# A change to a kernel

A Trainium2 kernel in Tile. Each change is traced through the code before it is run; then its result is given, and at the end why.

## The inputs

From the reference program:

~~~python
D_MODEL = 2048
BATCH = 1
SEQ = 256
DEPTH = 1
N_META = 16
BLOCK_Q = 128
D_MIX = D_MODEL
D_ATTN = D_MIX // 2
D_CONV = D_MIX - D_ATTN
ATTN_HEAD_DIM = 128
N_ATTN_HEADS = D_ATTN // ATTN_HEAD_DIM
CONV_GROUP_DIM = 128
N_CONV_GROUPS = D_CONV // CONV_GROUP_DIM
GROUP_DIM = 128
N_GROUPS = D_MIX // GROUP_DIM
CONV_WIDTH = 3
D_FF = -(-8 * D_MODEL // (3 * 256)) * 256
D_IN = 3 * D_ATTN + 3 * D_CONV + N_ATTN_HEADS
EPS = 1e-6
NEG = -1e30
GRID_W = 64
CTX_LEN = 256
MLA_HEADS = 8
MLA_NOPE = 128
MLA_ROPE = 64
MLA_V = 128
MLA_Q_RANK = 512
MLA_KV_RANK = 512
MLA_SCALE = (MLA_NOPE + MLA_ROPE) ** -0.5
ROPE_BASE = 10000.0
NA_HEADS = 4
NA_HEAD_DIM = 128
NA_KH = 8
NA_KW = 16
NA_SCALE = NA_HEAD_DIM ** -0.5
FN_GROUPS = 4
FN_CH = 128
MLA_WIDTH = MLA_HEADS * MLA_V
NA_WIDTH = NA_HEADS * NA_HEAD_DIM
FN_WIDTH = FN_GROUPS * FN_CH
MIX_WIDTH = MLA_WIDTH + NA_WIDTH + FN_WIDTH
IN_SPLITS = (MLA_Q_RANK, MLA_KV_RANK, MLA_ROPE, NA_WIDTH, NA_WIDTH, NA_WIDTH, FN_WIDTH)
def setup_inputs(seed=0):
    out = dict(first_inputs(seed))
    for name, value in second_inputs(seed + 1).items():
        if name != "x":
            out[name + "_2"] = value
    return out
def setup_inputs(seed=0):
    import zlib
    import numpy as np
    out = dict(_drawn_inputs(seed))
    spreads = {}
    factors = {'out_gain': 3.505,
     'norm_ffn': 4.808,
     'final_norm': 2.731,
     'g_attn_2': 8.0,
     'g_ffn_2': 4.315,
     'g_q_2': 8.0,
     'g_kv_2': 8.0,
     'na_rpb_2': 8.0,
     'conv_b_2': 4.97,
     'g_final_2': 2.781}
    for name, (base, spread) in spreads.items():
        noise = np.random.default_rng([zlib.crc32(name.encode()), seed]).standard_normal(out[name].shape)
        drawn = base * np.exp(spread * noise) if base else spread * noise
        out[name] = __import__('jax').numpy.asarray(drawn.astype(out[name].dtype))
    for name, factor in factors.items():
        out[name] = (out[name] * factor).astype(out[name].dtype)
    return out
~~~

## The kernel

This version passes the check below. Parts that the changes do not touch are left out, as marked.

~~~python
from contextlib import ExitStack
import numpy as np
import concourse.bacc as bacc
import concourse.bass as bass
import concourse.tile as tile
from concourse import mybir
from concourse.bass_utils import run_bass_kernel_spmd
F32 = mybir.dt.float32
F32R = mybir.dt.float32r
AF = mybir.ActivationFunctionType
ALU = mybir.AluOpType
AX = mybir.AxisListType
P = 128
D = 2048
KT = 16
S = 256
NM = 16
TX = S + NM
FF = 44
EPS = 1e-6
NEG = -1e30
NAS = 128 ** -0.5
MLAS = 192 ** -0.5
THIRDS = [(0, 16), (16, 30), (30, 44)]
MOD_PER_NS = 0.27e-3
LN_EXP = "natural_log_exp_and_others"
U = 8
BUFS = {
    "m0": 1, "m1": 1, "m2": 1, "m3": 1, "m4": 1, "m5": 1, "n4": 3, "s2a": 2, "s2b": 2, "s1a": 2, "s1b": 2,
    "s1c": 5, "gr": 2, "gv": 1, "gt": 1, "kr": 1, "nm": 2, "ll": 2, "mx": 2, "ca": 1, "cb": 1, "cc": 1,
}
PHASES = {"w1": 130, "w2": 264, "w3": 122, "w4": 264}
COLS = {}
def _cols():
    o = 0
    for name, n in (
        ("norm_mix", 16), ("out_gain", 16), ("norm_ffn", 16), ("final_norm", 16), ("g_attn", 16),
        ("g_ffn", 16), ("g_final", 16), ("g_q", 4), ("g_kv", 4), ("conv_w", 24), ("conv_w_2", 264),
        ("conv_b_2", 88), ("b_mod", 96), ("b_f", 1),
    ):
        COLS[name] = o
        o += n
    return o
NCOLS = _cols()
class Meter:
    def __init__(self, engine, cost):
        self.engine, self.cost, self.t = engine, cost, 0.0
    def __getattr__(self, name):
        f = getattr(self.engine, name)
        def call(*args, **kw):
            self.t += self.cost(name, args, kw)
            return f(*args, **kw)
        return call
def _free(ap):
    n = 1
    for x in ap.shape[1:]:
        n *= x
    return n
def _dve_cost(name, args, kw):
    out = args[0] if args else kw["out"]
    if name == "memset":
        return 0.0
    n = _free(args[1]) if name == "tensor_reduce" else _free(out)
    return 65 + n / (1.92 if name == "tensor_scalar" else 0.96)
def _pe_cost(name, args, kw):
    rhs = kw.get("rhs", args[1] if len(args) > 1 else None)
    n = _free(rhs)
    if name == "transpose":
        return 110.0
    if rhs.dtype == F32R:
        return 213.0 if n < 256 else 2 + n / 2.4
    return 8 + 4 * n / 2.4
class Stream:
    RAW = 4
    BUFS = 4
    LOOK = 3
    def __init__(self, nc, vector, ctx, tc, drams, hook):
# ... lines 78 to 80 left out
        self.raw_pool = ctx.enter_context(tc.tile_pool(name="wraw", bufs=self.RAW))
        self.w_pool = ctx.enter_context(tc.tile_pool(name="wsplit", bufs=self.BUFS))
# ... lines 83 to 87 left out
        self.raw = {}
        self.units = {}
    def load(self, n):
        while self.loaded < min(n, len(self.drams)):
            name, c = self.drams[self.loaded]
            t = self.raw_pool.tile([P, U, P], F32, tag="raw", name="raw")
            self.nc.sync.dma_start(out=t, in_=self.dr[name][c])
            self.raw[self.loaded] = t
            self.loaded += 1
    def prep(self, u):
        while self.prepped <= min(u, len(self.drams) - 1):
            v = self.prepped
            self.load(v + 1)
            src = self.raw.pop(v)
            wh = self.w_pool.tile([P, U, P], F32R, tag="wh", name="wh")
            wl = self.w_pool.tile([P, U, P], F32R, tag="wl", name="wl")
            self.nc.scalar.copy(wh, src)
            self.vector.tensor_tensor(wl, src, wh.bitcast(F32), op=ALU.subtract)
            self.units[v] = (wh, wl)
            self.units.pop(v - self.BUFS, None)
            self.load(v + 1 + self.RAW)
            self.prepped += 1
            self.hook()
    def take(self, key, look=None):
        u, i = divmod(self.pos, U)
        self.order[self.drams[u][0]].append(key)
        self.prep(u + (self.LOOK if look is None else look))
        self.pos += 1
        wh, wl = self.units[u]
        return wh, wl, i
    def pad(self):
        while self.pos % U:
            self.order[self.drams[self.pos // U][0]].append(None)
            self.pos += 1
def body(tc, d, ctx):
    nc = tc.nc
    V, A, T, G = Meter(nc.vector, _dve_cost), nc.scalar, Meter(nc.tensor, _pe_cost), nc.gpsimd
    const = ctx.enter_context(tc.tile_pool(name="const", bufs=1))
    big = ctx.enter_context(tc.tile_pool(name="big", bufs=1))
    scr = ctx.enter_context(tc.tile_pool(name="scr", bufs=1))
    pp = ctx.enter_context(tc.tile_pool(name="pp", bufs=3, space=bass.MemoryType.PSUM))
    ps2 = ctx.enter_context(tc.tile_pool(name="ps2", bufs=2, space=bass.MemoryType.PSUM))
    ps1 = ctx.enter_context(tc.tile_pool(name="ps1", bufs=1, space=bass.MemoryType.PSUM))
    tasks = []
    def tick():
        for g in list(tasks):
            try:
                next(g)
            except StopIteration:
                tasks.remove(g)
    def go(g):
        if next(g, tasks) is not tasks:
            tasks.append(g)
    def drain_until(act, k):
        while k not in act.done:
            tick()
    def drain():
        while tasks:
            tick()
    def pj():
        return pp.tile([P, 512], F32, tag="pj", name="pj")
    def st(shape, tag, dt=F32):
        return scr.tile(shape, dt, tag=tag, name=tag, bufs=BUFS[tag])
    MODW = 1024
# ... lines 152 to 156 left out
    modx = const.tile([P, 2, 96], F32, name="modx")
    modc = const.tile([P, 2, 32], F32, name="modc")
# ... lines 159 to 173 left out
    def mod_load():
        i = mod["i"]
        while mod["ld"] < min(i + 3, len(mod_list)) and mod_list[mod["ld"]][:2] == mod_list[i][:2]:
            mod_load_one()
# ... lines 178 to 203 left out
    def mod_one():
        next(mod["gen"], None)
    def hook():
        tick()
        V.t = max(V.t, T.t - 3000)
        if mod["on"] and mod["i"] < len(mod_list):
            while V.t + 1000 < T.t and mod["i"] < len(mod_list) and mod["n"] < (T.t - mod["t0"]) * MOD_PER_NS:
                t = V.t
                mod_one()
                if V.t == t:
                    break
                mod["n"] += 1
    ws = Stream(nc, V, ctx, tc, d, hook)
    cols = const.tile([P, NCOLS], F32, name="cols")
    A.preload_act_table_set(LN_EXP)
    nc.sync.dma_start(out=cols, in_=d["cols"])
    resid = const.tile([P, KT, TX], F32, name="resid")
    xr = resid[:, :, NM:TX]
    for g in range(4):
        nc.sync.dma_start(out=resid[:, 4 * g:4 * g + 4, :], in_=d["xT"][:, 4 * g:4 * g + 4, :])
        ws.load(g + 1)
    ident = const.tile([P, P], F32, name="ident")
    nc.sync.dma_start(out=ident, in_=d["ident"])
    ones = const.tile([P, P], F32, name="ones")
    V.memset(ones, 1.0)
    def col(name, i, n=1):
        o = COLS[name] + i
        return cols[:, o:o + n]
    class Act:
        def __init__(self, parts):
            self.parts = parts
            self.t = []
            self.done = set()
            for tl, n in parts:
                self.t += [(tl, i) for i in range(n)]
        def h(self, k, a=None, b=None):
            tl, i = self.t[k]
            return tl[:, i, 0, a:b]
        def l(self, k, a=None, b=None):
            tl, i = self.t[k]
            return tl[:, i, 1, a:b]
    def slots_a(n):
        return Act([
            (big.tile([P, 8, 2, n], F32R, tag="A1", name="A1"), 8),
            (big.tile([P, 4, 2, n], F32R, tag="A2a", name="A2a"), 4),
            (big.tile([P, 4, 2, n], F32R, tag="A2b", name="A2b"), 4),
        ])
    def slots_b(n):
        return Act([
            (big.tile([P, 8, 2, n], F32R, tag="B1", name="B1"), 8),
            (big.tile([P, 8, 2, n], F32R, tag="B2", name="B2"), 8),
        ])
    def split_from(act, k, src):
        h = act.h(k)
        A.copy(h, src)
        V.tensor_tensor(act.l(k), src, h.bitcast(F32), op=ALU.subtract)
        act.done.add(k)
    def mm3(out, tk, act, k, a, b, start, stop):
        wh, wl, i = tk
        assert k in act.done
        T.matmul(out, lhsT=wh[:, i, :], rhs=act.h(k, a, b), start=start, stop=False)
        T.matmul(out, lhsT=wh[:, i, :], rhs=act.l(k, a, b), start=False, stop=False)
        T.matmul(out, lhsT=wl[:, i, :], rhs=act.h(k, a, b), start=False, stop=stop)
    def proj(keys, act, ks, a, b, mid=None):
        pss = [pj() if i < 3 else ps2.tile([P, 512], F32, tag="S", name="S") for i in range(len(keys))]
        for n, k in enumerate(ks):
            for (w, c), ps in zip(keys, pss):
                mm3(ps[:, :b - a], ws.take((w, k, c)), act, k, a, b, n == 0, n == len(ks) - 1)
            if mid is not None:
                mid(n)
        return pss
    def proj_nat(w, act, nk, toks, c0, look=None, taken=None):
        pss = [pj() for _ in toks]
        for k in range(nk):
            if taken is None:
                tk = [ws.take((w, k, c0 + c)) for c in range(4)]
            else:
                tk = taken[k]
            wh, wl, i = tk[0]
            assert i % 4 == 0
            for t, ps in zip(toks, pss):
                xh, xl = act.h(k, P * t, P * t + P), act.l(k, P * t, P * t + P)
                T.matmul(ps, lhsT=xh, rhs=wh[:, i:i + 4, :], start=k == 0, stop=False)
                T.matmul(ps, lhsT=xh, rhs=wl[:, i:i + 4, :], start=False, stop=False)
                T.matmul(ps, lhsT=xl, rhs=wh[:, i:i + 4, :], start=False, stop=k == nk - 1)
        return pss
    def po(shape=(P, 512)):
        return ps1.tile(list(shape), F32, tag="po", name="po")
    def rsqrt(v, out):
        t = st([P, v.shape[-1]], "gt")
        A.activation(out, v, AF.Ln)
        A.activation(out, out, AF.Exp, scale=-0.5)
        A.activation(t, out, AF.Square)
        V.scalar_tensor_tensor(out=t, in0=t, scalar=-0.5, in1=v, op0=ALU.mult, op1=ALU.mult)
        V.scalar_tensor_tensor(out=out, in0=t, scalar=1.5, in1=out, op0=ALU.add, op1=ALU.mult)
    def rstd_of(ps, n, out):
        v = st([P, out.shape[-1]], "gv")
        V.tensor_scalar(v, ps, 1.0 / n, EPS, op0=ALU.mult, op1=ALU.add)
        rsqrt(v, out)
    h1 = slots_b(TX)
    acc = const.tile([P, 512], F32, name="acc")
    accs = st([P, TX], "s2b")
    def x_prep(k):
        g = col("norm_mix", k)
        h = h1.h(k)
        A.activation(h, resid[:, k, :], AF.Copy, scale=g)
        V.scalar_tensor_tensor(
            out=h1.l(k), in0=resid[:, k, :], scalar=g, in1=h.bitcast(F32), op0=ALU.mult, op1=ALU.subtract
        )
        h1.done.add(k)
        x = resid[:, k, :]
        if k == 0:
            G.tensor_tensor(acc[:, :TX], x, x, op=ALU.mult)
        elif k < 10:
            sq = st([P, TX], "s1c")
            G.tensor_tensor(sq, x, x, op=ALU.mult)
            G.tensor_tensor(acc[:, :TX], acc[:, :TX], sq, op=ALU.add)
        elif k == 10:
            A.activation(accs, x, AF.Square)
        else:
            sq = st([P, TX], "s1b")
            A.activation(sq, x, AF.Square)
            V.tensor_tensor(accs, accs, sq, op=ALU.add)
    rstds = st([P, 2, TX], "kr")
    rstd, rstd_sq = rstds[:, 0, :], rstds[:, 1, :]
    def x_stat():
        ps = po()
        T.matmul(ps[:, :TX], lhsT=ones, rhs=accs, start=True, stop=False)
        T.matmul(ps[:, :TX], lhsT=ones, rhs=acc[:, :TX], start=False, stop=True)
        rstd_of(ps[:, :TX], D, rstd)
        A.activation(rstd_sq, rstd, AF.Square)
    for k in range(KT):
        x_prep(k)
        if k in (0, 2, 5):
            ws.prep(ws.prepped)
    masks = st([P, 144 + TX], "cc")
    nc.sync.dma_start(out=masks, in_=d["masks"])
    mask0, mask1 = masks[:, 0:144], masks[:, 144:]
    sel = st([8, 8 * P], "ca")
    nc.sync.dma_start(out=sel, in_=d["sel"])
    csums = st([8, 2, 256 + TX], "cb")
    csum = [csums[:, 0, :], csums[:, 1, :]]
    V.memset(csums[:, :, 0:256], 0.0)
    y1 = slots_a(S)
    ALLK = list(range(KT))
    cs_box = {}
    def f_evac(ps):
        ft = st([8, 3, TX], "n4")
        fw = st([8, 2, TX], "n4")
        z, t, s = (ft[:, i, :] for i in range(3))
        w, q = fw[:, 0, :], fw[:, 1, :]
        V.tensor_tensor(z, ps[0:8, :TX], rstd[0:8, :], op=ALU.mult)
        V.tensor_scalar(z, z, col("b_f", 0)[0:8], None, op0=ALU.add)
        yield
        A.activation(t, z, AF.Abs)
        A.activation(t, t, AF.Tanh, scale=0.5)
        A.preload_act_table_set(LN_EXP)
        yield
        V.tensor_scalar(s, t, 3.0, None, op0=ALU.add)
        V.reciprocal(s, s)
        V.tensor_scalar(t, t, -1.0, 1.0, op0=ALU.mult, op1=ALU.add)
        V.tensor_tensor(s, s, t, op=ALU.mult)
        V.tensor_tensor(w, s, s, op=ALU.mult)
# ... lines 367 to 370 left out
        V.scalar_tensor_tensor(out=q, in0=q, scalar=1.0, in1=s, op0=ALU.add, op1=ALU.mult)
        V.tensor_scalar(z, z, 0.0, None, op0=ALU.min)
# ... lines 373 to 384 left out
    def gnorm(z, sq, j):
        yield
        yield
        yield
        ps = po()
        T.matmul(ps[:, :S], lhsT=ones, rhs=sq, start=True, stop=True)
        r = st([P, S], "gr")
        rstd_of(ps[:, :S], P, r)
        yield
        V.scalar_tensor_tensor(out=z, in0=z, scalar=col("out_gain", j), in1=r, op0=ALU.mult, op1=ALU.mult)
        split_from(y1, j, z)
    def attn1(h, q, hd):
        while "t" not in cs_box:
            yield
        for _ in range(4 if h == 0 else 2):
# ... lines 400 to 403 left out
        for i, n in ((0, 144), (1, TX)):
            ps = ps2.tile([P, 512], F32, tag="S", name="S")
# ... lines 406 to 408 left out
        tv = po()
        T.transpose(tv[:, 0:128], vt[:, 16:144], ident)
        T.transpose(tv[:, 128:256], vt[:, 144:272], ident)
        T.transpose(tv[0:16, 256:384], vt[:, 0:16], ident)
        vn = st([P, 384], "s2a")
        prob = []
        nm = st([P, 2], "nm")
        l = st([P, 2], "ll")
        for i, n in ((0, 144), (1, TX)):
            p = hd[:, 3 * TX:3 * TX + n] if i == 0 else hd[:, 2 * TX:3 * TX]
            V.tensor_tensor_reduce(
                p, sc[i][:, :n], mask0 if i == 0 else mask1, -1.0, -NEG * 10, ALU.add, ALU.min, nm[:, i:i + 1]
            )
            prob.append(p)
        A.copy(vn[:, 0:256], tv[:, 0:256])
        A.copy(vn[0:16, 256:384], tv[0:16, 256:384])
        for i, n in ((0, 144), (1, TX)):
            A.activation(
                prob[i], prob[i], AF.Exp, bias=nm[:, i:i + 1], scale=-1.0, accum_out=l[:, i:i + 1]
            )
        V.reciprocal(l, l)
# ... lines 430 to 433 left out
        t0 = ps2.tile([P, 512], F32, tag="T", name="T0")
        t1 = ps2.tile([P, 512], F32, tag="T", name="T1")
        T.transpose(t0[:, 0:128], prob[0][:, 16:144], ident)
        T.transpose(t0[:, 128:256], prob[1][:, 16:144], ident)
        T.transpose(t0[:, 256:384], prob[1][:, 144:272], ident)
        T.transpose(t1[0:16, 0:128], prob[0][:, 0:16], ident)
        T.transpose(t1[0:16, 128:256], prob[1][:, 0:16], ident)
        ptm = st([P, 512 + 128], "s2b")
        pt, pm = ptm[:, 0:384], ptm[0:16, 384:640]
        A.copy(pt, t0[:, :384])
        V.tensor_copy(pm, t1[0:16, :256])
        yield
        ps = po()
        T.matmul(ps[:, :S], lhsT=vn[:, 0:128], rhs=pt[:, 0:256], start=True, stop=False)
        T.matmul(ps[:, :S], lhsT=vn[0:16, 256:384], rhs=pm, start=False, stop=False)
        T.matmul(ps[:, 128:256], lhsT=vn[:, 128:256], rhs=pt[:, 256:384], start=False, stop=True)
        o = st([P, S], "s1b")
        sq = st([P, S], "s1c")
        A.copy(o, ps[:, :S])
        A.activation(sq, ps[:, :S], AF.Square)
        yield from gnorm(o, sq, h)
    def q_evac(ps):
        q = st([P, S], "s1a")
        V.scalar_tensor_tensor(out=q, in0=ps[:, :S], scalar=NAS, in1=rstd[:, NM:], op0=ALU.mult, op1=ALU.mult)
        return q
    def kv_evac(ps, t):
        V.tensor_tensor(t, ps[:, :TX], rstd, op=ALU.mult)
    def head_tile():
        return st([P, 4 * TX], "n4")
    def first_group():
        pss = [pj() for _ in range(3)]
        keys = [("w_in_f", 0), ("w_in", 0), ("w_in", 8)]
        rng = [(0, TX), (NM, TX), (0, TX)]
        for k in ALLK:
            for (w, c), (a, b), ps in zip(keys, rng, pss):
                mm3(ps[:, :b - a], ws.take((w, k, c)), h1, k, a, b, k == 0, k == KT - 1)
            if k == 13:
                x_stat()
        return pss
    pf, pq, pk = first_group()
    q = q_evac(pq)
    hd = head_tile()
    kv_evac(pk, hd[:, 0:TX])
    go(f_evac(pf))
    mod["on"] = True
    mod["t0"] = T.t
    for h in range(8):
        if h > 0:
            q = q_evac(proj([("w_in", h)], h1, ALLK, NM, TX)[0])
            hd = head_tile()
            kv_evac(proj([("w_in", 8 + h)], h1, ALLK, 0, TX)[0], hd[:, 0:TX])
        kv_evac(proj([("w_in", 16 + h)], h1, ALLK, 0, TX)[0], hd[:, TX:2 * TX])
        go(attn1(h, q, hd))
    def conv_mix(ps, gc, u, y, box, j):
        V.tensor_tensor(u, ps[:, :258], gc, op=ALU.mult)
        V.tensor_tensor(u, u, rstd_sq[:, 14:TX], op=ALU.mult)
        yield
        A.activation(y, u[:, 2:258], AF.Copy, scale=col("conv_w", 16 + j))
        yield
        V.scalar_tensor_tensor(out=y, in0=u[:, 1:257], scalar=col("conv_w", 8 + j), in1=y, op0=ALU.mult, op1=ALU.add)
        V.scalar_tensor_tensor(out=y, in0=u[:, 0:256], scalar=col("conv_w", j), in1=y, op0=ALU.mult, op1=ALU.add)
        V.tensor_tensor(y, y, rstd[:, NM:], op=ALU.mult)
        box.append(y)
    def conv_out(ps, box, j):
        while not box:
            yield
        y = box[0]
        z = st([P, S], "s1b")
        sq = st([P, S], "s1c")
        V.tensor_tensor(z, ps[:, :S], y, op=ALU.mult)
        yield
        A.activation(sq, z, AF.Square)
        yield from gnorm(z, sq, 8 + j)
    for j in range(8):
        ps = proj([("w_in", 32 + j)], h1, ALLK, 14, TX)[0]
        cv = st([P, 3, TX], "n4")
        gc, u, y = cv[:, 0, :258], cv[:, 1, :258], cv[:, 2, :S]
        A.copy(gc, ps[:, :258])
        box = []
        go(conv_mix(proj([("w_in", 40 + j)], h1, ALLK, 14, TX)[0], gc, u, y, box, j))
        go(conv_out(proj([("w_in", 24 + j)], h1, ALLK, NM, TX)[0], box, j))
    ws.pad()
    hf = slots_b(S)
    def acc_add(sq, first):
        if first:
            V.tensor_copy(acc[:, :S], sq)
        else:
            V.tensor_tensor(acc[:, :S], acc[:, :S], sq, op=ALU.add)
    def out1_evac(ps, j):
# ... lines 523 to 525 left out
        h = hf.h(j)
        sq = st([P, S], "s1c")
        A.activation(h, xr[:, j, :], AF.Copy, scale=g)
        A.activation(sq, xr[:, j, :], AF.Square)
        yield
        V.scalar_tensor_tensor(
            out=hf.l(j), in0=xr[:, j, :], scalar=g, in1=h.bitcast(F32), op0=ALU.mult, op1=ALU.subtract
        )
        hf.done.add(j)
        acc_add(sq, j == 0)
    def groups_first(n, first):
        yield list(range(first))
        for j in range(first, n):
            yield [j]
    mod["on"] = False
    for js in groups_first(KT, 5):
        mod["on"] = len(js) == 1
        mid = (lambda n: drain() if n == 14 else None) if len(js) > 1 else None
        pss = proj([("w_out", j) for j in js], y1, ALLK, 0, S, mid)
        for j, ps in zip(js, pss):
            go(out1_evac(ps, j))
    ws.pad()
    rf = st([P, S], "kr")
    def ffn1_stat():
        ps = po()
        T.matmul(ps[:, :S], lhsT=ones, rhs=acc[:, :S], start=True, stop=True)
        rstd_of(ps[:, :S], D, rf)
    def g_evac(ps, g):
        t = g["t"] = st([P, S], "s1b")
        V.tensor_tensor(t, ps[:, :S], rf, op=ALU.mult)
        yield
        A.activation(t, t, AF.Silu)
        yield
        V.tensor_tensor(t, t, rf, op=ALU.mult)
        g["done"] = True
    def u_evac(ps, g, act, i):
        while "done" not in g:
            yield
        g = g["t"]
        V.tensor_tensor(g, ps[:, :S], g, op=ALU.mult)
        yield
        h = act.h(i)
        A.copy(h, g)
        yield
        V.tensor_tensor(act.l(i), g, h.bitcast(F32), op=ALU.subtract)
        act.done.add(i)
    mod["ln"] = False
    act = slots_a(S)
    acc2 = acc
    def down1_evac(ps, j, last):
        V.tensor_tensor(xr[:, j, :], xr[:, j, :], ps[:, :S], op=ALU.add)
        if last:
            yield
            sq = st([P, 512], "s2a")
            A.activation(sq[:, 0:S], xr[:, j, :], AF.Square)
            A.activation(sq[:, S:], xr[:, j, :], AF.Square, scale=col("final_norm", j))
            yield
            if j == 0:
                V.tensor_copy(acc2, sq)
            else:
                V.tensor_tensor(acc2, acc2, sq, op=ALU.add)
    ctx_state = {}
    def mod_finish_a():
        for t, n in ((modx, 96), (modc, 32)):
            V.tensor_tensor(t[:, 0, 0:32], t[:, 0, 0:32], t[:, 1, 0:32], op=ALU.add)
            V.tensor_tensor(t[:, 0, 0:32], t[:, 0, 0:32], col("b_mod", 0, 32), op=ALU.add)
            V.scalar_tensor_tensor(
                out=t[:, 1, 0:16], in0=t[:, 0, 16:32], scalar=1.0, in1=col("g_attn", 0, 16),
                op0=ALU.add, op1=ALU.mult,
            )
    def mod_finish_b():
        V.tensor_tensor(modx[:, 0, 32:96], modx[:, 0, 32:96], modx[:, 1, 32:96], op=ALU.add)
        V.tensor_tensor(modx[:, 0, 32:96], modx[:, 0, 32:96], col("b_mod", 32, 64), op=ALU.add)
        V.scalar_tensor_tensor(
            out=modx[:, 1, 64:80], in0=modx[:, 0, 64:80], scalar=1.0, in1=col("g_ffn", 0, 16),
            op0=ALU.add, op1=ALU.mult,
        )
    def norm_group(src, r, gt, go_, sht, sho, dst, g):
        t = st([P, 4, S], "n4")
        rb = r.unsqueeze(1).to_broadcast([P, 4, S])
        V.tensor_tensor(t, src, rb, op=ALU.mult)
        yield
        for i in range(4):
            k = 4 * g + i
            A.activation(
                t[:, i, :], t[:, i, :], AF.Identity,
                scale=gt[:, go_ + k:go_ + k + 1], bias=sht[:, sho + k:sho + k + 1],
            )
            A.copy(dst.h(k), t[:, i, :])
# ... lines 615 to 619 left out
    def ctx_prep():
        mod_finish_a()
        ca = st([P, 4, S], "n4")
        for g in range(4):
            t = st([P, 4, S], "n4") if g else ca
            G.dma_start(out=t, in_=d["ctxT"][:, 4 * g:4 * g + 4, :])
            A.activation(t, t, AF.Square)
            if g:
                V.tensor_tensor(ca, ca, t, op=ALU.add)
            yield
        V.tensor_tensor(ca[:, 0:2, :], ca[:, 0:2, :], ca[:, 2:4, :], op=ALU.add)
        V.tensor_tensor(ca[:, 0, :], ca[:, 0, :], ca[:, 1, :], op=ALU.add)
        yield
        ps = po()
        T.matmul(ps[:, :S], lhsT=ones, rhs=ca[:, 0, :], start=True, stop=True)
        rc = st([P, S], "gr")
        rstd_of(ps[:, :S], D, rc)
        yield
        ch = slots_b(S)
        ctx_state["h"] = ch
        for g in range(4):
            t = st([P, 4, S], "n4")
            G.dma_start(out=t, in_=d["ctxT"][:, 4 * g:4 * g + 4, :])
            yield
            yield from norm_group(t, rc, modc[:, 1, :], 0, modc[:, 0, :], 0, ch, g)
    first = True
    for ti, (f0, f1) in enumerate(THIRDS):
        act.done.clear()
        lst = [(w, f) for f in range(f0, f1) for w in ("w_gate", "w_up")]
        g = None
        i = 0
        while i < len(lst):
            n = 5 if first else 1
            mid = (lambda n: ffn1_stat() if n == 8 else None) if first else None
            first = False
            keys = lst[i:i + n]
            pss = proj(keys, hf, ALLK, 0, S, mid)
            for (w, f), ps in zip(keys, pss):
                if w == "w_gate":
                    g = {}
                    go(g_evac(ps, g))
                else:
                    go(u_evac(ps, g, act, f - f0))
                if n > 1:
                    drain()
            i += n
        last = ti == 2
        if last:
            while mod["i"] < len(mod_list):
                mod_one()
            A.preload_act_table_set(LN_EXP)
            go(ctx_prep())
        for j in range(KT):
            ps = pj()
            for k in range(f0, f1):
                if k == f1 - 1 and j == 0:
                    drain_until(act, k - f0)
                mm3(ps[:, :S], ws.take(("w_down", k, j)), act, k - f0, 0, S, k == f0, k == f1 - 1)
            go(down1_evac(ps, j, last))
    ws.pad()
    mod_finish_b()
    xh = slots_a(S)
    def x2_norm():
        for _ in range(4):
            yield
        ps = po()
        T.matmul(ps, lhsT=ones, rhs=acc2, start=True, stop=True)
        r1 = st([P, S], "gr")
        r2 = st([P, S], "gr")
        v2 = st([P, S], "s1a")
        V.tensor_copy(v2, ps[:, S:])
        rstd_of(ps[:, :S], D, r1)
        yield
        t = st([P, S], "s1a")
        V.tensor_tensor(t, r1, r1, op=ALU.mult)
        V.tensor_tensor(t, t, v2, op=ALU.mult)
        rstd_of(t, D, r2)
        yield
        for g in range(4):
            for i in range(4):
                k = 4 * g + i
                V.scalar_tensor_tensor(
                    out=xr[:, k, :], in0=xr[:, k, :], scalar=col("final_norm", k), in1=r1,
                    op0=ALU.mult, op1=ALU.mult,
                )
            yield
            yield from norm_group(xr[:, 4 * g:4 * g + 4, :], r2, modx[:, 1, :], 0, modx[:, 0, :], 0, xh, g)
            yield
    kns = [st([P, 2, 512], "m%d" % i) for i in range(2)]
    vns = [st([P, 2, 512], "m%d" % i) for i in (2, 3)]
    kr = st([P, 512], "kr")
    ckvc = st([P, 4, S], "m4")
    def kn(h):
        return kns[h // 2][:, h % 2, :]
    def vn(t):
        return vns[t // 2][:, t % 2, :]
    ch = ctx_state["h"]
    dftl = st([P, 2, 2, S], "ca")
    G.dma_start(out=dftl, in_=d["dftl"])
    cb = st([P, 4, S], "cb")
    rope, wfn = cb[:, 0:2, :], cb[:, 2:4, :].rearrange("p a (b c) -> p (a b) c", c=P)
    G.dma_start(out=rope, in_=d["rope"])
    G.dma_start(out=wfn, in_=d["w_fnet"])
    cc = st([P, 3 * P], "cc")
    perm, dftc = cc[:, 0:P], cc[:, P:]
    G.dma_start(out=perm, in_=d["perm"])
    G.dma_start(out=dftc, in_=d["dftc"])
    tasks.append(x2_norm())
    def lat_norm(src, gain):
        sq = st([P, 4, S], "n4")
        A.activation(sq, src, AF.Square)
        yield
        V.tensor_tensor(sq[:, 0:2, :], sq[:, 0:2, :], sq[:, 2:4, :], op=ALU.add)
# ... lines 733 to 735 left out
        ps = po()
# ... lines 737 to 745 left out
        ps = proj([("kn", c)], ch, ALLK, 0, S)[0]
        A.copy(kn(c)[:, S:], ps[:, :S])
    for c in range(4):
        ps = proj([("ckv", c)], ch, ALLK, 0, S)[0]
        A.copy(ckvc[:, c, :], ps[:, :S])
    ps = proj([("kr", 0)], ch, ALLK, 0, S)[0]
    A.copy(kr[:, S:], ps[:, :S])
    for t, ps in enumerate(proj_nat("vn", ch, KT, (0, 1), 0)):
        A.copy(vn(2 + t), ps)
    go(lat_norm(ckvc, "g_kv"))
    mla_in = big.tile([P, 16, S], F32, tag="B1", name="mla_in")
    qn, fx, cq, ckv = (mla_in[:, 4 * i:4 * i + 4, :] for i in range(4))
    y2b = big.tile([P, 8, 2, S], F32R, tag="B2", name="y2b")
    def y2_split(tl, i, src):
        h = tl[:, i, 0, :]
        A.copy(h, src)
        V.tensor_tensor(tl[:, i, 1, :], src, h.bitcast(F32), op=ALU.subtract)
    def softmax_tail(prob, l):
        V.reciprocal(l, l)
        for i in range(2):
            V.tensor_scalar(prob[i], prob[i], l[:, i:i + 1], None, op0=ALU.mult)
    def pv(prob, vsl, tl, i, gap=2):
        pts = []
        for half in range(2):
            tp = ps2.tile([P, 512], F32, tag="T", name="T0")
# ... lines 771 to 782 left out
        for _ in range(gap):
            yield
        ps = po()
# ... lines 786 to 791 left out
    def na_head(h):
# ... lines 793 to 796 left out
        nm = st([P, 2], "nm")
        l = st([P, 2], "ll")
        prob = []
        for qi in range(2):
            ps = ps2.tile([P, 512], F32, tag="S", name="S")
# ... lines 802 to 810 left out
    def fourier(g):
        x = fx[:, g, :]
        ps = ps2.tile([P, 512], F32, tag="S", name="S")
# ... lines 814 to 818 left out
        ps = pj()
# ... lines 820 to 829 left out
        ps = ps2.tile([P, 512], F32, tag="T", name="T0")
        T.matmul(ps[:, :S], lhsT=wfn[:, g, :], rhs=sp, start=True, stop=True)
        y2_split(y2b, 4 + g, ps[:, :S])
    def seq(*gens):
        for g in gens:
            yield from g
            yield
    for c in range(4):
        ps = proj([("qn", c)], xh, ALLK, 0, S)[0]
        A.activation(qn[:, c, :], ps[:, :S], AF.Copy, scale=NAS)
    for c in range(4):
        ps = proj([("kn", c)], xh, ALLK, 0, S)[0]
        A.copy(kn(c)[:, :S], ps[:, :S])
    for t, ps in enumerate(proj_nat("vn", xh, KT, (0, 1), 0)):
# ... lines 844 to 846 left out
        ps = proj([("ckv", c)], xh, ALLK, 0, S)[0]
# ... lines 848 to 850 left out
        ps = proj([("cq", c)], xh, ALLK, 0, S)[0]
        A.copy(cq[:, c, :], ps[:, :S])
    go(lat_norm(cq, "g_q"))
    def rope_apply(dst, raw):
        ps = po()
        T.matmul(ps[:, :S], lhsT=perm, rhs=raw, start=True, stop=True)
        t = st([P, S], "s1c")
        V.tensor_tensor(t, ps[:, :S], rope[:, 1, :], op=ALU.mult)
        V.tensor_tensor(dst, raw, rope[:, 0, :], op=ALU.mult)
        V.tensor_tensor(dst, dst, t, op=ALU.add)
    ps = proj([("kr", 0)], xh, ALLK, 0, S)[0]
    A.copy(kr[:, :S], ps[:, :S])
    for c in range(4):
        ps = proj([("fx", c)], xh, ALLK, 0, S)[0]
# ... lines 865 to 869 left out
    ckvt = big.tile([P, 4, 2, 512], F32R, tag="A1", name="ckvn")
    cqt = big.tile([P, 4, 2, S], F32R, tag="A2a", name="cqn")
# ... lines 872 to 874 left out
    def half_split(tl, i, a, src):
        h = tl[:, i, 0, a:a + S]
        A.copy(h, src)
        V.tensor_tensor(tl[:, i, 1, a:a + S], src, h.bitcast(F32), op=ALU.subtract)
# ... lines 879 to 890 left out
        for _ in g:
            pass
    vm = [None, None]
    def v_half(g):
        tk = [[ws.take(("uv", k, 4 * g + c), look=2 if k > 1 else None) for c in range(4)] for k in range(4)]
        if g == 0:
            t0 = big.tile([P, 4, 512], F32, tag="A2b", name="vm0")
# ... lines 898 to 910 left out
    def tick_slow():
        for g in list(slow):
            if next(g, slow) is slow:
                slow.remove(g)
    def mla_head(h, q, qr, k):
        e = 64 * (h % 2)
        pr = st([P, 2, 512], "n4")
        mx = st([P, 2], "mx")
        nm = st([P, 2], "nm")
        l = st([P, 2], "ll")
        prob = []
        for qi in range(2):
            ps = ps2.tile([P, 512], F32, tag="S", name="S")
# ... lines 924 to 934 left out
    KQ = list(range(4))
    y2a_box["t"] = big.tile([P, 8, 2, S], F32R, tag="B1", name="y2a")
    qr = None
    v_half(0)
    for h in range(8):
# ... lines 940 to 945 left out
        ps = proj([("uqn", h)], cqn, KQ, 0, S)[0]
        q = st([P, S], "s1a")
        A.copy(q, ps[:, :S])
        ps = proj([("uk", h)], ckvn, KQ, 0, 512)[0]
        k_ = st([P, 512], "s2a")
        V.tensor_copy(k_, ps)
        if h % 2 == 0:
            rope_apply(qr, qr)
        tick_slow()
        slow.append(mla_head(h, q, qr, k_))
    ws.pad()
    y2 = Act([(y2a_box["t"], 8), (y2b, 8)])
    y2.done |= set(range(16))
    K2 = list(range(8, 16)) + list(range(8))
    hf2 = slots_a(S + 2)
    def out2_evac(ps, j):
        V.scalar_tensor_tensor(
            out=xr[:, j, :], in0=ps[:, :S], scalar=modx[:, 0, 32 + j:33 + j], in1=xr[:, j, :],
            op0=ALU.mult, op1=ALU.add,
        )
        yield
        sq = st([P, S], "s1c")
        g = modx[:, 1, 64 + j:65 + j]
        h = hf2.h(j, 0, S)
        A.activation(h, xr[:, j, :], AF.Copy, scale=g)
        A.activation(sq, xr[:, j, :], AF.Square)
        yield
        V.scalar_tensor_tensor(
            out=hf2.l(j, 0, S), in0=xr[:, j, :], scalar=g, in1=h.bitcast(F32), op0=ALU.mult, op1=ALU.subtract
        )
        hf2.done.add(j)
        acc_add(sq, j == 0)
    def shift_cols():
        for (tl, n), k0 in zip(hf2.parts, (0, 8, 12)):
            sh = modx[:, 0, 48 + k0:48 + k0 + n].unsqueeze(2).to_broadcast([P, n, 2])
            A.copy(tl[:, :, 0, S:S + 2], sh)
            V.tensor_tensor(tl[:, :, 1, S:S + 2], sh, tl[:, :, 0, S:S + 2].bitcast(F32), op=ALU.subtract)
    def out2_mid(n):
        if n in (1, 5, 9):
            tick_slow()
        if n == 9:
            assert not slow
    for js in groups_first(KT, 3):
        pss = proj([("w_out2", j) for j in js], y2, K2, 0, S, out2_mid if len(js) > 1 else None)
        if len(js) > 1:
            shift_cols()
        for j, ps in zip(js, pss):
            go(out2_evac(ps, j))
    ws.pad()
    rf2 = st([P, S], "gr")
    def ffn2_stat():
        ps = po()
        T.matmul(ps[:, :S], lhsT=ones, rhs=acc[:, :S], start=True, stop=True)
        rstd_of(ps[:, :S], D, rf2)
    act2 = slots_b(S)
    def conv_evac(ps, c, box):
        u = st([P, S], "s1c")
        s1 = st([P, 1], "nm")
        y = st([P, S], "s1b" if c < FF else "s1a")
        w = [col("conv_w_2", 88 * j + c) for j in range(3)]
        V.tensor_tensor(u, ps[:, :S], rf2, op=ALU.mult)
        A.copy(s1, ps[:, S:S + 1])
        yield
        A.activation(u, u, AF.Identity, bias=s1)
        A.activation(y, u, AF.Identity, scale=w[1], bias=col("conv_b_2", c))
        yield
        V.scalar_tensor_tensor(
            out=y[:, 1:], in0=u[:, 0:S - 1], scalar=w[0], in1=y[:, 1:], op0=ALU.mult, op1=ALU.add
        )
        V.scalar_tensor_tensor(
            out=y[:, :S - 1], in0=u[:, 1:S], scalar=w[2], in1=y[:, :S - 1], op0=ALU.mult, op1=ALU.add
        )
        yield
        if c < FF:
            A.activation(y, y, AF.Silu)
            box["g"] = y
            return
        V.tensor_tensor(y, y, box["g"], op=ALU.mult)
        yield
        i = box["i"]
        h = act2.h(i)
        A.copy(h, y)
        yield
        V.tensor_tensor(act2.l(i), y, h.bitcast(F32), op=ALU.subtract)
        act2.done.add(i)
    first = True
    for ti, (f0, f1) in enumerate(THIRDS):
        act2.done.clear()
        lst = [c for f in range(f0, f1) for c in (f, FF + f)]
        i = 0
        while i < len(lst):
            n = 5 if first else 1
            mid = (lambda n: ffn2_stat() if n == 8 else None) if first else None
            keys = [("w_up2", c) for c in lst[i:i + n]]
            pss = proj(keys, hf2, ALLK, 0, S + 2, mid)
            for (_, c), ps in zip(keys, pss):
                if c < FF:
                    box = {"i": c - f0}
                go(conv_evac(ps, c, box))
                if first:
                    drain()
            first = False
            i += n
        last = ti == 2
        for j in range(KT):
            ps = pj()
            for k in range(f0, f1):
                if k == f1 - 1 and j == 0:
                    drain_until(act2, k - f0)
                mm3(ps[:, :S], ws.take(("w_down2", k, j)), act2, k - f0, 0, S, k == f0, k == f1 - 1)
            V.scalar_tensor_tensor(
                out=xr[:, j, :], in0=ps[:, :S], scalar=modx[:, 0, 80 + j:81 + j], in1=xr[:, j, :],
                op0=ALU.mult, op1=ALU.add,
            )
            if last:
                if j == 0:
                    A.preload_act_table_set(LN_EXP)
                sq = st([P, S], "s1c")
                A.activation(sq, xr[:, j, :], AF.Square)
                acc_add(sq, j == 0)
                A.activation(xr[:, j, :], xr[:, j, :], AF.Copy, scale=col("g_final", j))
    ws.pad()
    ps = po()
    T.matmul(ps[:, :S], lhsT=ones, rhs=acc[:, :S], start=True, stop=True)
    r = st([P, S], "gr")
    rstd_of(ps[:, :S], D, r)
    for g in range(4):
        o = st([P, 4, S], "n4")
        V.tensor_tensor(o, xr[:, 4 * g:4 * g + 4, :], r.unsqueeze(1).to_broadcast([P, 4, S]), op=ALU.mult)
        nc.sync.dma_start(out=d["out"][:, 4 * g:4 * g + 4, :], in_=o)
    assert ws.pos == U * len(ws.drams)
    return ws.order
SHAPES = {
    "cols": [P, NCOLS], "xT": [P, KT, TX], "ctxT": [P, KT, S], "ident": [P, P], "masks": [P, 144 + TX],
    "sel": [8, 8 * P], "w_mod": [2, 96, P, 1024], "c_bc": [2, P, 1024],
    "cc_bc": [2, P, 1024], "perm": [P, P], "rope": [P, 2, S], "dftc": [P, 2 * P], "dftl": [P, 2, 2, S],
    "w_fnet": [P, 4, P], "na_bias": [4, P, 2, 512],
}
SHAPES.update({n: [c, P, U, P] for n, c in PHASES.items()})
def build():
    nc = bacc.Bacc("TRN2", target_bir_lowering=False, num_devices=1)
    d = {n: nc.dram_tensor(n, s, F32, kind="ExternalInput").ap() for n, s in SHAPES.items()}
    d["out"] = nc.dram_tensor("out", [P, KT, S], F32, kind="ExternalOutput").ap()
    with tile.TileContext(nc) as tc, ExitStack() as ctx:
        with tc.manual_schedule():
            order = body(tc, d, ctx)
    nc.finalize()
    return nc, order
def _colform(a):
    return np.ascontiguousarray(np.asarray(a).reshape(-1, P).T)
def _constants():
    c = {"ident": np.eye(P, dtype=np.float32)}
    qi = np.arange(P)
    m0 = np.zeros((P, 144), np.float32)
    m0[np.arange(144)[None, :] > qi[:, None] + NM] = NEG
    m1 = np.zeros((P, TX), np.float32)
    m1[np.arange(TX)[None, :] > qi[:, None] + NM + P] = NEG
    c["masks"] = np.concatenate([m0, m1], axis=1)
    sel = np.zeros((8, 8, P), np.float32)
    for h in range(8):
        sel[h, h] = -1.0
    c["sel"] = sel.reshape(8, 8 * P)
    perm = np.zeros((P, P), np.float32)
    for i in range(P):
        perm[i ^ 16, i] = 1.0
    c["perm"] = perm
    freqs = np.float32(10000.0) ** (-np.arange(16, dtype=np.float32) / np.float32(16))
    pos = np.arange(S)
    ang = np.zeros((64, S), np.float32)
    sgn = np.zeros((64, 1), np.float32)
    for i in range(64):
        p = pos // 64 if i < 32 else pos % 64
        ang[i] = p.astype(np.float32) * freqs[i % 16]
        sgn[i] = -1.0 if i % 32 < 16 else 1.0
    rp = np.stack([np.cos(ang), np.sin(ang) * sgn], axis=1).astype(np.float32)
    c["rope"] = np.concatenate([rp, rp], axis=0)
    k = np.arange(P)
    a = 2 * np.pi * (np.outer(k, k) % P) / P
    c["dftc"] = np.concatenate([np.cos(a), np.sin(a)], axis=1).astype(np.float32)
    t = np.arange(S)
    a = 2 * np.pi * (np.outer(t, t) % S) / S
    sc = 1.0 / np.sqrt(float(S * P))
    dl = np.stack([np.cos(a) * sc, -np.sin(a) * sc], axis=1)
    c["dftl"] = np.ascontiguousarray(dl.reshape(2, P, 2, S).transpose(1, 0, 2, 3)).astype(np.float32)
    return c
def _na_bias(rpb):
    q = np.arange(S)
    r, w = q // 64, q % 64
    start = np.clip(w - 8, 0, 64 - 16)
    inside = (w[None, :] >= start[:, None]) & (w[None, :] < start[:, None] + 16)
    rr = r[None, :] - r[:, None] + 7
    rc = np.where(inside, w[None, :] - w[:, None] + 15, 0)
    b = np.zeros((4, S, 512), np.float32)
    b[:, :, :S] = np.where(inside[None], rpb[:, rr, rc], np.float32(NEG))
    return np.ascontiguousarray(b.reshape(4, 2, P, 512).transpose(0, 2, 1, 3))
def kernel(
    x, meta, norm_mix, w_in, b_f, conv_w, out_gain, w_out, norm_ffn, w_gate, w_up, w_down,
    final_norm, c_2, ctx_2, c_ctx_2, w_mod_2, b_mod_2, g_attn_2, g_ffn_2, w_in_2, g_q_2, w_uq_2,
    g_kv_2, w_ukv_2, na_rpb_2, w_fnet_2, w_out_2, w_up_2, conv_w_2, conv_b_2, w_down_2,
    g_final_2,
):
    nc, order = build()
    n = lambda a: np.asarray(a)
    ins = _constants()
    cols = np.zeros((P, NCOLS), np.float32)
    for name, a in (
        ("norm_mix", norm_mix), ("out_gain", out_gain), ("norm_ffn", norm_ffn), ("final_norm", final_norm),
        ("g_attn", g_attn_2), ("g_ffn", g_ffn_2), ("g_final", g_final_2), ("g_q", g_q_2), ("g_kv", g_kv_2),
        ("conv_w", conv_w), ("conv_w_2", conv_w_2), ("conv_b_2", conv_b_2), ("b_mod", b_mod_2),
    ):
# ... lines 1156 to 1164 left out
    for nm, a in (("c_bc", c_2), ("cc_bc", c_ctx_2)):
# ... lines 1166 to 1196 left out
~~~

## The check

Each version is built for the chip and then run in the instruction-level simulator with its race detector on. The run must end, and the outputs must be finite and agree with the reference within bounds. A version can fail by a data race, a semaphore race, a deadlock, NaN or inf, wrong values, a read of memory that it has not written, or a refusal by the build. The simulator fills memory that was never written with NaN and refuses most reads of bytes that still belong to an earlier tile. Tile gives a tile its slot at its first write; tiles of one tag take their slots in the order in which the code first writes them, while other ready work may be reordered; a deadlock over slots is found when the kernel is built.

## Change 1, to the kernel above

~~~diff
--- before.py
+++ after.py
@@ -26,7 +26,7 @@
 LN_EXP = "natural_log_exp_and_others"
 U = 8
 BUFS = {
-    "m0": 1, "m1": 1, "m2": 1, "m3": 1, "m4": 1, "m5": 1, "n4": 3, "s2a": 2, "s2b": 2, "s1a": 2, "s1b": 2,
+    "m0": 1, "m1": 1, "m2": 1, "m3": 1, "m4": 1, "m5": 1, "n4": 3, "s2a": 2, "s2b": 2, "s1a": 2, "s1b": 3,
     "s1c": 5, "gr": 2, "gv": 1, "gt": 1, "kr": 1, "nm": 2, "ll": 2, "mx": 2, "ca": 1, "cb": 1, "cc": 1,
 }
 PHASES = {"w1": 130, "w2": 264, "w3": 122, "w4": 264}
@@ -272,6 +272,13 @@
             if mid is not None:
                 mid(n)
         return pss
+    def down(w, js, act, f0, f1):
+        pss = [pj() for _ in js]
+        for k in range(f0, f1):
+            drain_until(act, k - f0)
+            for j, ps in zip(js, pss):
+                mm3(ps[:, :S], ws.take((w, k, j)), act, k - f0, 0, S, k == f0, k == f1 - 1)
+        return pss
     def proj_nat(w, act, nk, toks, c0, look=None, taken=None):
         pss = [pj() for _ in toks]
         for k in range(nk):
@@ -459,7 +466,7 @@
     def kv_evac(ps, t):
         V.tensor_tensor(t, ps[:, :TX], rstd, op=ALU.mult)
     def head_tile():
-        return st([P, 4 * TX], "n4")
+        return st([P, 3 * TX + 144], "n4")
     def first_group():
         pss = [pj() for _ in range(3)]
         keys = [("w_in_f", 0), ("w_in", 0), ("w_in", 8)]
@@ -575,15 +582,16 @@
     def down1_evac(ps, j, last):
         V.tensor_tensor(xr[:, j, :], xr[:, j, :], ps[:, :S], op=ALU.add)
         if last:
-            yield
-            sq = st([P, 512], "s2a")
-            A.activation(sq[:, 0:S], xr[:, j, :], AF.Square)
-            A.activation(sq[:, S:], xr[:, j, :], AF.Square, scale=col("final_norm", j))
-            yield
-            if j == 0:
-                V.tensor_copy(acc2, sq)
-            else:
-                V.tensor_tensor(acc2, acc2, sq, op=ALU.add)
+            for i, scale in enumerate((1.0, col("final_norm", j))):
+                yield
+                sq = st([P, S], "s1c")
+                A.activation(sq, xr[:, j, :], AF.Square, scale=scale)
+                yield
+                part = acc2[:, S * i:S * i + S]
+                if j == 0:
+                    V.tensor_copy(part, sq)
+                else:
+                    V.tensor_tensor(part, part, sq, op=ALU.add)
     ctx_state = {}
     def mod_finish_a():
         for t, n in ((modx, 96), (modc, 32)):
@@ -660,8 +668,6 @@
                     go(g_evac(ps, g))
                 else:
                     go(u_evac(ps, g, act, f - f0))
-                if n > 1:
-                    drain()
             i += n
         last = ti == 2
         if last:
@@ -669,18 +675,14 @@
                 mod_one()
             A.preload_act_table_set(LN_EXP)
             go(ctx_prep())
-        for j in range(KT):
-            ps = pj()
-            for k in range(f0, f1):
-                if k == f1 - 1 and j == 0:
-                    drain_until(act, k - f0)
-                mm3(ps[:, :S], ws.take(("w_down", k, j)), act, k - f0, 0, S, k == f0, k == f1 - 1)
-            go(down1_evac(ps, j, last))
+        for js in groups_first(KT, 3):
+            for j, ps in zip(js, down("w_down", js, act, f0, f1)):
+                go(down1_evac(ps, j, last))
     ws.pad()
     mod_finish_b()
     xh = slots_a(S)
     def x2_norm():
-        for _ in range(4):
+        for _ in range(5):
             yield
         ps = po()
         T.matmul(ps, lhsT=ones, rhs=acc2, start=True, stop=True)
@@ -998,6 +1000,20 @@
         T.matmul(ps[:, :S], lhsT=ones, rhs=acc[:, :S], start=True, stop=True)
         rstd_of(ps[:, :S], D, rf2)
     act2 = slots_b(S)
+    def down2_evac(ps, j, last):
+        V.scalar_tensor_tensor(
+            out=xr[:, j, :], in0=ps[:, :S], scalar=modx[:, 0, 80 + j:81 + j], in1=xr[:, j, :],
+            op0=ALU.mult, op1=ALU.add,
+        )
+        if last:
+            if j == 0:
+                A.preload_act_table_set(LN_EXP)
+            yield
+            sq = st([P, S], "s1c")
+            A.activation(sq, xr[:, j, :], AF.Square)
+            A.activation(xr[:, j, :], xr[:, j, :], AF.Copy, scale=col("g_final", j))
+            yield
+            acc_add(sq, j == 0)
     def conv_evac(ps, c, box):
         u = st([P, S], "s1c")
         s1 = st([P, 1], "nm")
@@ -1042,28 +1058,13 @@
                 if c < FF:
                     box = {"i": c - f0}
                 go(conv_evac(ps, c, box))
-                if first:
-                    drain()
             first = False
             i += n
         last = ti == 2
-        for j in range(KT):
-            ps = pj()
-            for k in range(f0, f1):
-                if k == f1 - 1 and j == 0:
-                    drain_until(act2, k - f0)
-                mm3(ps[:, :S], ws.take(("w_down2", k, j)), act2, k - f0, 0, S, k == f0, k == f1 - 1)
-            V.scalar_tensor_tensor(
-                out=xr[:, j, :], in0=ps[:, :S], scalar=modx[:, 0, 80 + j:81 + j], in1=xr[:, j, :],
-                op0=ALU.mult, op1=ALU.add,
-            )
-            if last:
-                if j == 0:
-                    A.preload_act_table_set(LN_EXP)
-                sq = st([P, S], "s1c")
-                A.activation(sq, xr[:, j, :], AF.Square)
-                acc_add(sq, j == 0)
-                A.activation(xr[:, j, :], xr[:, j, :], AF.Copy, scale=col("g_final", j))
+        for js in groups_first(KT, 3):
+            for j, ps in zip(js, down("w_down2", js, act2, f0, f1)):
+                go(down2_evac(ps, j, last))
+    drain()
     ws.pad()
     ps = po()
     T.matmul(ps[:, :S], lhsT=ones, rhs=acc[:, :S], start=True, stop=True)
~~~

### Trace

1. The diff, in order.
 - `BUFS["s1b"]` goes from 2 to 3. The widest printed tile of that tag is [P, 272] F32, 1088 B.
 - New `down`: up to three `pj` banks, k outer and j inner, with `drain_until` at each k.
 - `head_tile` shrinks from 1088 to 960 columns, tag `n4`.
 - `down1_evac` replaces one [P,512] `s2a` tile by two [P,256] `s1c` tiles in turn and writes `acc2` by halves.
 - `drain()` after each evacuation of the first FFN1 group is removed.
 - Both down loops become `groups_first(KT, 3)`.
 - `x2_norm` yields five times, not four.
 - `down2_evac` is a new generator using `s1c` and `acc`.
 - `drain()` in FFN2's first group is removed, and a `drain()` is added before the last statistic.

2. Space. The third `s1b` slot adds 1088 B. The `n4` slot drops to 4*S = 1024 columns, 256 B less in each of three slots, 768 B. Net growth is 320 B. The total cannot be formed, because the mod buffers stand in left-out lines. This stays a small risk.

3. `head_tile`. Printed uses are `hd[:, 0:TX]`, `hd[:, TX:2 * TX]`, `hd[:, 2 * TX:3 * TX]` and `hd[:, 3 * TX:3 * TX + 144]`. The last ends at 816+144 = 960, exactly the new width. Parts of `attn1` are left out. No printed access runs over.

4. `down`, weights. Does the new take order break `Stream`? Keys carry (w, k, j), and `ws.order` records them as taken. A 16-wide third takes 48 + 13*16 = 256, or 32 units. A 14-wide third takes 42 + 13*14 = 224, or 28 units. Totals and final alignment are unchanged. At unit u, `prep` reaches u+3 and reuses the slot of u-1, whose matmuls are already issued. How the host packs `order` is partly left out. Closed as far as printed.

5. `down`, PSUM. Three `pj()` tiles meet `bufs=3`. Each evacuation's first statement reads `ps` inside `go`, before the next `pj` tile is written. Three accumulation groups interleave, but each has its own [P,512] F32 tile, 2 KiB, hence its own bank. The Trainium skill's PSUM page says a `first_mm` clears bits over its bank and the quadrants written, so the groups do not clear each other. Closed.

6. `down1_evac`. One task holds at most one `sq`. After `go`: tick 1 squares, tick 2 adds the first half, tick 3 squares, tick 4 adds the second half. Three tasks start together, and later ones arrive about every 1.75 ticks, so `s1c` with five slots suffices. j=0 precedes j=1 in `tasks`, so each `tensor_copy` into a half precedes the adds. For j=15 the final add is at tick 4. `x2_norm`, appended later, yields on ticks 1 to 5 and reads `acc2` on tick 6. Closed by the task order.

7. FFN1's first group without `drain`. Five `go` calls start g0, u0, g1, u1, g2. Each `g_evac` first writes an `s1b` tile, so three are live: this matches the new 3. The `u_evac` tasks find no "done" and yield without writing. The next `proj` takes 16 keys, 2 units, 2 ticks: tick 1 does the Silu; tick 2 sets "done" and the following u task multiplies its PSUM. Ticks 3 and 4 copy and subtract, finishing g0's tile. The fourth `s1b` tile comes in the `go` after tick 4. The next PSUM tile reuses gate 0's bank, already read; the one after reuses gate 1's, read in its `go` too; up 0's, read on tick 2, comes after them. Closed.

8. FFN2's first group without `drain`. `n = 5` gives c = 0, 44, 1, 45, 2. Each `go(conv_evac(...))` runs to the first `yield`, which includes
 `V.tensor_tensor(u, ps[:, :S], rf2, op=ALU.mult)` and `A.copy(s1, ps[:, S:S + 1])`.
 The `u` tile is `s1c`, five slots for five tasks. The `y` tile is first written after the yield: three `s1b` and two `s1a`, matching 3 and 2. `s1 = st([P, 1], "nm")` has `"nm": 2`. Can five of these be written before the first is freed?

9. Each `s1` has one reader, `A.activation(u, u, AF.Identity, bias=s1)`, after the first yield. It is issued only by the next tick. Between the five `go` calls there is now no `tick`: `go` only calls `next(g, tasks)`, and the removed `if first: drain()` was the only thing advancing earlier tasks in that loop. The code order on ScalarE is therefore copy s1#0, copy s1#1, copy s1#2, copy s1#3, copy s1#4, then the five bias reads during the next `proj`.

10. Slots: s1#0 and s1#1 take both `nm` slots. The first write of s1#2 needs s1#0 released, which needs the bias read of task 0. That read is an ACT instruction placed after copy s1#2 in the code. The Trainium skill's PSUM page gives ScalarE a strict FIFO queue, so an instruction waiting at the head holds those behind it. Copy s1#2 waits for an instruction behind it: a cycle.

11. Could reordering lift the read ahead of copy s1#2? The body runs under `with tc.manual_schedule():`, and its hand-made interleaving of generators suggests emission in code order. If ready work on ACT were moved forward, the read of s1#0 could go first and free a slot. That is the main doubt; the name of the context speaks against it. Earlier the `drain()` freed each `s1` before the next, so two slots sufficed.

12. `down2_evac`. xr[j] is squared and then scaled on the same engine, and `acc_add` follows one tick later. The last three units cause no `prep` and so no tick, but the added `drain()` precedes the final matmul on `acc`. Closed.

13. Weighing. The `s1b` count was raised for three live gate tiles, but `nm` stayed at 2 while five `s1` tiles now become live at once. In code order this is a certain slot cycle, found at build, before any value is computed. Space growth and the left-out lines are lesser risks. The forecast is a deadlock over `nm` in the first FFN2 group.

Verdict before the run: it deadlocks (chance of passing: 12 in 100).

### Result

The version deadlocked.

~~~text
DeadlockException: Deadlock detected!
Tile nm_19171 (needed by I-19174, InstTensorCopy from kernel.py::1023) is waiting for a slot of tag 'nm' (without tag= or offset=, a tile's tag is its name) of pool 'scr' (bufs=2); all of that tag's slots are held by nm_19161, nm_19166.
Tile raw_19190 (needed by I-19191, InstDMACopy from kernel.py::94) is waiting for a slot of tag 'raw' (without tag= or offset=, a tile's tag is its name) of pool 'wraw' (bufs=4); all of that tag's slots are held by raw_19044, raw_19074, raw_19104, raw_19134.
If the tiles on a line above must be live at the same time, raise bufs= for their tag or give some of them another tag.
  line 1148, in kernel: nc, order = build()
  line 1090, in build: with tile.TileContext(nc) as tc, ExitStack() as ctx:
~~~

## Trying a fix

Steps 8 to 10 found it: nm_19171 is the third `s1`, held off by nm_19161 and nm_19166 with bufs=2. `s1` can ride in `u`'s spare columns. The same slip awaits `s1a`: on tick 3, c=46's `y` meets those of 44 and 45.

~~~diff
--- before.py
+++ after.py
@@ -1016,7 +1016,7 @@
             acc_add(sq, j == 0)
     def conv_evac(ps, c, box):
-        u = st([P, S], "s1c")
-        s1 = st([P, 1], "nm")
-        y = st([P, S], "s1b" if c < FF else "s1a")
+        t = st([P, S + 1], "s1c")
+        u, s1 = t[:, :S], t[:, S:]
+        y = st([P, S], "s1b" if c < FF else "s2a" if c % 2 else "s1a")
         w = [col("conv_w_2", 88 * j + c) for j in range(3)]
         V.tensor_tensor(u, ps[:, :S], rf2, op=ALU.mult)
~~~

Five `u` tiles now carry five `s1` columns in `s1c`'s five slots; 257 columns fit its 272. In the burst `s1a` holds 44 and 46 and `s2a` holds 45, so tick 3 needs no slot freed on tick 5. No printed FFN2 line uses `s2a` otherwise, and no bytes are added. The removed `drain()` stays removed. The SBUF total and values stay unproven, as lesser risks. Chance of passing: 86 in 100.

The patched version passed the check.

The pass shows that the patched version builds and that its outputs agree with the reference within the bounds; it was not run on a chip. For the check the patch cures the fault: each `s1` has storage of its own for as long as its `u` lives, and the `drain()` stays removed. It takes back no part of the change. A later `s1` now also waits for the last access of the tile whose `s1c` slot it takes. The `s2a` choice for odd `c` was not run alone, so its need rests on the count of ticks.

## Why change 1 failed

The deciding rule is Tile's: a slot is taken at the first write and comes free only after the tile's last access. The removed `if first: drain()` protected these lines, since it finished each task before the next one started. The same rule governs the `s1a` shortage, which the runs did not show: with two slots, a third `y` may be first written only after the subtract that ends one of the two before it.

On a chip. The build stops while the instructions are being ordered, so no program exists and nothing reaches a chip.

The trace in hindsight. The forecast was right, and steps 8 to 10 decided it. A later `proj` of one key gives 2 ticks, as step 7 counts.

Step 8 counts the first five tasks rightly but falls short where it lets "matching 3 and 2" stand for enough `s1a` slots, because it stops at the first five tasks. The key c = 46 starts after tick 2, while c = 44 and c = 45 hold their tiles until the subtract on tick 5. By that count two slots would close a second cycle behind the first.

Step 11's doubt, whether ready work could lift the bias read ahead, is settled by the deadlock: it did not. Step 2's doubt about space is settled for the patched version, which builds with `s1b` at 3 and no slot or width added beyond the change. Step 4's packing still rests partly on left-out lines, though the pass speaks for it.

To carry over. When a drain between generator starts is removed, count for each tag how many tiles are live at once, including [P, 1] tiles. Carry the count past the burst to the tasks that start while the first ones still hold their tiles, and compare it with the slots in `BUFS`. A count above the slots is a deadlock when the access that would free a slot stands behind the waiting write in a queue whose order is fixed, as under `tc.manual_schedule()` here, or depends, directly or through other work, on that write or on work behind it in such a queue; otherwise the write only waits.
